# A change to a kernel

A Trainium2 kernel in raw Bass. Each change is traced through the code before it is run; then its result is given, and at the end why.

## The inputs

From the reference program:

~~~python
D_MODEL = 1024
BATCH = 1
SEQ = 1024
DEPTH = 1
PLE_DIM = 256
RWKV_WIDTH = 512
RWKV_HEAD = 64
RWKV_HEADS = RWKV_WIDTH // RWKV_HEAD
DECAY_LORA = 64
AAA_LORA = 64
GATE_LORA = 128
GMLP_WIDTH = D_MODEL - RWKV_WIDTH
GMLP_HEADS = 8
GMLP_HEAD = GMLP_WIDTH // GMLP_HEADS
CHUNK = 128
D_FF = 2816
RMS_EPS = 1e-6
LN_EPS = 1e-5
GN_EPS = 64e-5
RWKV_COLS = 3 * RWKV_WIDTH + DECAY_LORA + AAA_LORA + GATE_LORA
IN_COLS = RWKV_COLS + 2 * GMLP_WIDTH
RWKV_SPLITS = (RWKV_WIDTH, 2 * RWKV_WIDTH, 3 * RWKV_WIDTH,
               3 * RWKV_WIDTH + DECAY_LORA, 3 * RWKV_WIDTH + DECAY_LORA + AAA_LORA)
kernel_name = 'hybrid_rwkv7_chunked_gmlp_macaron_ple'
~~~

The reference program's inputs, by name, type and shape:

~~~text
x: float32 [1, 1024, 1024]
p: float32 [1, 1, 1024, 256]
norm_ffn1: float32 [1, 1024]
ffn1_w1: float32 [1, 1024, 2816]
ffn1_w3: float32 [1, 1024, 2816]
ffn1_w2: float32 [1, 2816, 1024]
norm_mix: float32 [1, 1024]
w_in: float32 [1, 1024, 2816]
shift_mu: float32 [1, 1792]
rwkv_w0: float32 [1, 512]
rwkv_w_decay: float32 [1, 64, 512]
rwkv_a0: float32 [1, 512]
rwkv_w_aaa: float32 [1, 64, 512]
rwkv_w_gate: float32 [1, 128, 512]
rwkv_k_k: float32 [1, 512]
rwkv_k_a: float32 [1, 512]
rwkv_r_k: float32 [1, 8, 64]
rwkv_gn_g: float32 [1, 512]
rwkv_gn_b: float32 [1, 512]
sgu_ln_g: float32 [1, 512]
sgu_ln_b: float32 [1, 512]
sgu_w_s: float32 [1, 8, 128, 128]
sgu_b_s: float32 [1, 8, 128]
w_out: float32 [1, 1024, 1024]
norm_ffn2: float32 [1, 1024]
ffn2_w1: float32 [1, 1024, 2816]
ffn2_w3: float32 [1, 1024, 2816]
ffn2_w2: float32 [1, 2816, 1024]
norm_ple: float32 [1, 1024]
w_ple_gate: float32 [1, 1024, 1024]
w_ple: float32 [1, 256, 1024]
norm_final: float32 [1024]
~~~

## The kernel

This version passes the check below. Parts that the changes do not touch are left out, as marked.

~~~python
from contextlib import ExitStack
import numpy as np
import concourse.bass as bass
from concourse import mybir
F32 = mybir.dt.float32
F32R = mybir.dt.float32r
U32 = mybir.dt.uint32
ALU = mybir.AluOpType
ACT = mybir.ActivationFunctionType
AX_X = mybir.AxisListType.X
P = 128
NB = 512
# ... lines 13 to 19 left out
        self.name, self.iters, self.body, self.first = name, iters, body, first_unit
# ... lines 21 to 30 left out
def build(nc, io, out):
    x, p = io["x"], io["p"]
    T, D = x.shape[1], x.shape[2]
    F = io["ffn1_w1"].shape[2]
    KD = D // P
    HALVES = T // NB
# ... lines 37 to 40 left out
    IN_COLS = io["w_in"].shape[2]
    assert D == UNIT and HALVES == 2 and FT % 2 == 0 and IN_COLS % (2 * P) == 0
    stages, unit = {}, 0
    for name, iters, body, ring, start, raw_ring, width in (
        ("ffn1", FT // 2, 6, SPLIT_SLOTS, 0, RAW_SLOTS, UNIT),
        ("w_in", IN_COLS // P // 2, 2, 2, 0, 2, UNIT),
        ("w_out", KD // 2, 2, 2, 0, 2, UNIT),
        ("ffn2", FT // 2, 6, SPLIT_SLOTS, 2, RAW_SLOTS, UNIT),
# ... lines 49 to 59 left out
    ZT = IN_COLS // P
# ... lines 61 to 63 left out
    with ExitStack() as ctx:
# ... lines 65 to 70 left out
        hT = sb("hT", [P, KD, T])
# ... lines 72 to 83 left out
        NORMS = ("ffn1", "mix", "ffn2", "ple", "final")
# ... lines 85 to 98 left out
        sq = sb("sq", [P, 4, NB])
# ... lines 100 to 105 left out
        with ExitStack() as ffn_phase:
# ... lines 107 to 109 left out
            hid = sb("hid", [P, 2, NB], F32, ffn_phase)
# ... lines 111 to 117 left out
        assert HALVES * NB == T
# ... lines 119 to 215 left out
        raw_ready = {n: [sem(f"raw_ready_{n}{i}") for i in range(s.raw_ring)] for n, s in stages.items()}
        high_done = sem("high_done")
        w_split = sem("w_split")
        w_free = sem("w_free")
        const_ready = sem("const_ready")
        made = sem("made")
        x_ready = [sem(f"x_ready{i}") for i in range(TT // 2)]
        x_turned = sem("x_turned")
        vecs_turned = sem("vecs_turned")
        vecs_ready = sem("vecs_ready")
        x_used_act = sem("x_used_act")
        x_used_dve = sem("x_used_dve")
        tiles = HALVES * KD
        SUMMED_BY_POOL = ("ffn1", "mix", "ple")
        NORM_PER = dict(squared=tiles, summed=tiles, spread=HALVES, rooted=HALVES, inverted=HALVES,
                        high=tiles, ready=tiles)
        norm = {k: sem(f"norm_{k}") for k in NORM_PER}
# ... lines 233 to 242 stand in the diff
                      ("up", "scaled", "silued", "banks_free", "product", "high", "hid_ready", "down", "added")}
        pT = {k: sem(f"p_{k}") for k in ("loaded", "turned", "high", "ready")}
        gate = {k: sem(f"gate_{k}") for k in ("done", "scaled", "sigmoid", "product", "added")}
        gain_ready = sem("gain_ready")
        fin = {k: sem(f"result_{k}") for k in ("turned", "copied", "stored0", "stored1", "stored2", "stored3")}
        def items(last):
            return [(0, 0), (1, 0), (0, 1), (1, 1)] if last else [(0, 0), (0, 1), (1, 0), (1, 1)]
        def frees(m, last):
            return (1 if m >= 2 else 0) if last else m % 2
        if True:
            win = {k: sem(f"w_in_{k}") for k in ("done", "copied")}
            z_stored = [sem("z_stored0"), sem("z_stored1")]
            mix_consts = sem("mix_consts")
            mix_made = sem("mix_made")
            ws_turned = sem("ws_turned")
            ws_placed = sem("ws_placed")
            y_high = sem("y_high")
# ... lines 260 to 264 left out
            z_scratch = nc.dram_tensor("z_scratch", (ZT * P, T + 1), F32, kind="Internal").ap()
            PER = dict(
# ... lines 267 to 270 left out
                v_norm=1, v_affine=2, mixed=1, mixed_b=1, sgu=1,
# ... lines 272 to 280 left out
        io_w = {"ffn1": ("ffn1_w1", "ffn1_w3", "ffn1_w2"), "ffn2": ("ffn2_w1", "ffn2_w3", "ffn2_w2")}
# ... lines 282 to 290 left out
        def _(sp):
# ... lines 292 to 300 left out
            def load_u_and_v(c):
                sp.dma_start(gc[:], z_scratch[SHIFTED * P:ZT * P, bass.ds(c * C + 1, C)]
                             .rearrange("(k p) c -> p k c", p=P)).then_inc(ev["g_loaded"], 16)
            def load_chunk(c):
# ... lines 305 to 307 left out
                if isinstance(c, int):
                    for j in range(2):
                        sp.wait_ge(z_stored[j], 16 * (1 + ZT // 2))
                sp.wait_ge(ev["sgu"], at("sgu", c - 1))
                load_u_and_v(c)
            for s in stages.values():
                if s.name == "w_out":
                    for j in range(2):
                        sp.wait_ge(z_stored[j], 16 * (1 + SHIFTED // 2))
# ... lines 317 to 319 left out
                with sp.Fori(0, s.iters) as i:
                    for j in range(s.body):
                        u = i * s.body + (s.first + j)
                        sp.wait_ge(w_split, u + (1 + RAW_SLOTS - s.raw_ring))
                        slot = s.raw_at(j)
                        dst = raw[:, slot:slot + UNIT]
# ... lines 326 to 330 left out
                        if s.name == "gate":
                            sp.dma_start(
                                raw[:, slot + UNIT:slot + s.unit].rearrange("p (k c) -> p k c", c=P),
# ... lines 334 to 337 left out
                sp.wait_ge(fin[f"stored{t}"], 16 * (TT // 4))
        @block.gpsimd
        def _(pool):
            pool.sem_inc(w_split, RAW_SLOTS)
            pool.memset(ident[:], 0.0).then_inc(made, 1)
            pool.memset(ones[:], 1.0).then_inc(made, 1)
            pool.memset(inv_width[:], 1.0 / D).then_inc(made, 1)
            pool.memset(zero[:], 0.0).then_inc(made, 1)
            pool.memset(neg_half[:], -0.5).then_inc(made, 1)
            pool.memset(rms_eps[:], 1e-6).then_inc(made, 1)
            pool.wait_ge(made, 6)
            pool.affine_select(out=ident[:], in_=ident[:], compare_op=ALU.not_equal, fill=1.0,
                               base=0, pattern=[[-1, P]], channel_multiplier=1).then_inc(made, 1)
            if True:
                for k, n in PER.items():
                    pool.sem_inc(ev[k], 2 * n)
            NORM_OF = {"ffn1": "ffn1", "w_in": "mix", "gate": "ple"}
            def norm_part(name):
# ... lines 356 to 361 stand in the diff
                        else:
                            pool.wait_ge(norm["summed"], in_norm(name, "summed", n))
                            pool.tensor_tensor(sums[:, h, :], sums[:, h, :], sq[:, n % 4, :],
                                               ALU.add).then_inc(norm["summed"], 1)
            def mix_constants():
                pool.wait_ge(ffn["ffn1"]["added"], 4 + stages["ffn1"].iters * 2 * KD)
                pool.memset(zout[:, :, 0:1], 0.0).then_inc(mix_made, 1)
                pool.wait_ge(mix_consts, 16 * MIX_CONSTS)
                rk = VECTORS["rwkv_r_k"]
                pool.tensor_tensor(rk_heads[:], vecs[:, rk:rk + KR].unsqueeze(2).to_broadcast([P, KR, 2]),
                                   head_cols.unsqueeze(1).to_broadcast([P, KR, 2]),
                                   ALU.mult).then_inc(mix_made, 1)
                ka = VECTORS["rwkv_k_a"]
                pool.tensor_tensor(ka_rest[:], ones[:].to_broadcast([P, KR]), vecs[:, ka:ka + KR],
                                   ALU.subtract).then_inc(mix_made, 1)
            def shift(c, tiles, k):
                n = tiles.stop - tiles.start
                mu0 = VECTORS["shift_mu"]
                mu = vecs[:, mu0 + tiles.start:mu0 + tiles.stop].unsqueeze(2).to_broadcast([P, n, C])
                pool.tensor_tensor(zs[:, tiles, :], zc[:, tiles, 0:C], zc[:, tiles, 1:C + 1],
                                   ALU.subtract).then_inc(ev["shifted"], 1)
                pool.wait_ge(ev["shifted"], at("shifted", c, k + 1))
                pool.tensor_tensor(zs[:, tiles, :], zs[:, tiles, :], mu, ALU.mult).then_inc(ev["shifted"], 1)
                pool.wait_ge(ev["shifted"], at("shifted", c, k + 2))
                pool.tensor_tensor(zs[:, tiles, :], zs[:, tiles, :], zc[:, tiles, 1:C + 1],
                                   ALU.add).then_inc(ev["shifted"], 1)
            def wide(name, k=KR):
                v = VECTORS[name]
                return vecs[:, v:v + k].unsqueeze(2).to_broadcast([P, k, C])
            def pool_lora(c):
                pool.wait_ge(ev["z_loaded"], at("z_loaded", c))
                pool.wait_ge(ev["a_raw"], at("a_raw", c - 1))
                shift(c, slice(LORA, SHIFTED), 0)
            def pool_v_rs(c):
                pool.wait_ge(ev["v_ve"], at("v_ve", c))
                pool.tensor_tensor(v_rs[:], v_mv[:, 1:2], neg_half[:], ALU.pow).then_inc(ev["v_rs"], 1)
            def pool_front(c, first=False):
                pool.wait_ge(ev["nat_turned"], at("nat_turned", c - 1))
                pool.wait_ge(ev["pr_ready"], at("pr_ready", c - 1))
                pool.wait_ge(ev["k_ready"], at("k_ready", c - 1))
                shift(c, slice(0, LORA), 3)
# ... lines 403 to 410 stand in the diff
                pool.tensor_tensor(kkT[:], kz, wide("rwkv_k_k"), ALU.mult).then_inc(ev["kk_raw"], 1)
                pool.wait_ge(ev["kk_raw"], at("kk_raw", c, 1))
                pool.tensor_tensor(tmpT[:], kkT[:], kkT[:], ALU.mult).then_inc(ev["kk_raw"], 1)
                if not first:
                    pool_v_rs(c)
# ... lines 416 to 421 stand in the diff
                pool.tensor_tensor(kpT[:], kpT[:], ka_rest[:].unsqueeze(2).to_broadcast([P, KR, C]),
                                   ALU.add).then_inc(ev["kp"], 1)
                pool.wait_ge(ev["kp"], at("kp", c, 2))
                pool.tensor_tensor(kpT[:], kpT[:], kz, ALU.mult).then_inc(ev["kp"], 1)
# ... lines 426 to 433 stand in the diff
                pool.tensor_tensor(vn[:], vn[:], ln_b[:], ALU.add).then_inc(ev["v_affine"], 1)
            def head_wide(x):
                return x.unsqueeze(2).to_broadcast([P, G, HD])
            def heads(x):
                return x.rearrange("p (h d) -> p h d", d=HD)
            def pool_tail(c, par):
                pool.wait_ge(ev["var"], at("var", c))
                pool.tensor_tensor(var[:], var[:], neg_half[:].to_broadcast([P, G]), ALU.pow).then_inc(ev["y_rs"], 1)
                pool.wait_ge(ev["y_rs"], at("y_rs", c))
                pool.tensor_tensor(heads(yc[:]), heads(yc[:]), head_wide(var[:]), ALU.mult).then_inc(ev["y_fin"], 1)
                for k, (op, other) in enumerate(((ALU.mult, gn_g), (ALU.add, gn_b), (ALU.add, bv),
                                                 (ALU.mult, g_nat[par]))):
                    pool.wait_ge(ev["y_fin"], at("y_fin", c, k + 1))
                    pool.tensor_tensor(yc[:], yc[:], other[:], op).then_inc(ev["y_fin"], 1)
            def pool_rest(c, par, first, last):
                if not last:
                    pool_lora(c + 1)
# ... lines 451 to 507 left out
        def _(pe):
            pe.sem_inc(w_free, SPLIT_SLOTS)
# ... lines 510 to 513 left out
            def half(h):
                return slice(h * NB, (h + 1) * NB)
            def turn_vecs():
                pe.wait_ge(const_ready, 16 * len(VECTORS))
                pe.transpose(psum[:, 0, 0:n_rows], vec_rows[:], ident[0:n_rows, 0:n_rows]).then_inc(vecs_turned, 1)
            def turn_x(h):
                for t in range(h * (TT // 2), (h + 1) * (TT // 2)):
                    if t % 2 == 0:
                        pe.wait_ge(x_ready[t // 2], 16)
                    for q in range(2):
                        if t >= 2:
                            pe.wait_ge(x_used_dve if q == 0 else x_used_act, t - 1)
                        for k in range(4):
                            m = pe.transpose(psum[:, 4 + 2 * (t % 2) + q, k * P:(k + 1) * P],
                                             xs[:, t, (4 * q + k) * P:(4 * q + k + 1) * P], ident[:])
                        m.then_inc(x_turned, 1)
            def spread_sums(name, h):
                if name == "ffn1" and h == 0:
                    pe.wait_ge(x_used_dve, TT)
                    pe.wait_ge(x_used_act, TT)
                if name in ("mix", "ple"):
                    s = ffn["ffn1" if name == "mix" else "ffn2"]
# ... lines 536 to 541 stand in the diff
                          start=True, stop=True).then_inc(norm["spread"], 1)
            def ready(name, h, k):
                pe.wait_ge(norm["ready"], in_norm(name, "ready", h * KD + k + 1))
            def ffn_products(name, st):
                s = ffn[name]
                pe.sem_inc(s["banks_free"], 2)
                pe.sem_inc(s["added"], 4)
                def group(i, first):
                    for f in range(2):
                        for h in range(HALVES):
                            for w in range(2):
                                u = 2 * f + w
                                if h == 0:
                                    pe.wait_ge(w_split, i * 6 + (st.first + u + 1 + RAW_SLOTS))
                                bank = 2 * h + w
                                if w == 0:
                                    pe.wait_ge(s["banks_free"], i * 4 + (2 * f + h + 1))
                                for k in range(KD):
                                    if first and f == 0 and w == 0:
                                        ready(name, h, k)
                                    m = products(psum[:, bank, :], st.split_at(u) + k * P,
                                                 aH[:, k, half(h)], aL[:, k, half(h)],
# ... lines 564 to 576 stand in the diff
                        pe.wait_ge(s["hid_ready"], i * 4 + (3 + h))
                        for d in range(KD):
                            bank = 4 + (h * KD + d) % 4
                            pe.wait_ge(s["added"], i * (2 * KD) + (h * KD + d + 1))
                            for f in range(2):
                                m = products(psum[:, bank, :], st.split_at(4 + f) + d * P,
                                             hidH[:, f, half(h)], hidL[:, f, half(h)],
                                             f == 0, f == 1)
                            m.then_inc(s["down"], 1)
                group(0, True)
                with pe.Fori(1, st.iters) as i:
                    group(i, False)
            def turn_p():
                pe.wait_ge(pT["loaded"], 16)
                for t in range(TT):
                    if t >= 2:
                        pe.wait_ge(pT["ready"], t - 1)
                    for k in range(KP):
# ... lines 595 to 597 left out
            def gate_products(st):
                pe.sem_inc(gate["added"], 2)
                def group(i, first, last):
                    for m, (j, h) in enumerate(items(last)):
# ... lines 602 to 604 left out
                        for k in range(KD):
                            if first and j == 0:
                                ready("ple", h, k)
                            products(psum[:, 2 * (m % 2), :], w + k * P, aH[:, k, half(h)],
                                     aL[:, k, half(h)], k == 0, k == KD - 1)
                        for k in range(KP):
                            mm_ = products(psum[:, 2 * (m % 2) + 1, :], w + UNIT + k * P,
                                           pTH[:, k, half(h)], pTL[:, k, half(h)],
                                           k == 0, k == KP - 1)
                        mm_.then_inc(gate["done"], 1)
                        if first and j == 0:
                            spread_sums("ple", h)
# ... lines 617 to 622 left out
            def result_sums(h):
                pe.wait_ge(tile_summed, in_tiles("final", tiles - (2 if h == 0 else 0)))
# ... lines 625 to 627 left out
                m.then_inc(norm["spread"], 1)
            def turn_result():
                pe.wait_ge(norm["rooted"], in_norm("final", "rooted", 1))
                for t in range(TT):
                    if t == TT // 2:
                        result_sums(1)
                    for q in range(2):
# ... lines 635 to 637 left out
                        for k in range(4):
                            m = pe.transpose(psum[:, bank, k * P:(k + 1) * P],
                                             hT[:, 4 * q + k, t * P:(t + 1) * P], ident[:])
                        m.then_inc(fin["turned"], 1)
            def w_in_products(st):
                pe.sem_inc(win["copied"], 4)
                def group(i, first):
                    for j in range(2):
                        pe.wait_ge(w_split, i * 2 + (st.first + j + 1 + RAW_SLOTS))
                        for h in range(HALVES):
                            n = 2 * j + h
                            pe.wait_ge(win["copied"], i * 4 + (n + 1))
                            for k in range(KD):
                                if first and j == 0:
                                    ready("mix", h, k)
                                m = products(psum[:, n, :], st.split_at(j) + k * P, aH[:, k, half(h)],
                                             aL[:, k, half(h)], k == 0, k == KD - 1)
                            m.then_inc(win["done"], 1)
                            if first and j == 0:
                                spread_sums("mix", h)
# ... lines 658 to 662 left out
            def w_out_products(st):
                pe.sem_inc(w_out_added, 4)
                def group(i, first, last):
                    for n, (j, h) in enumerate(items(first or last)):
                        pe.wait_ge(w_split, i * 2 + (st.first + j + 1 + RAW_SLOTS))
                        pe.wait_ge(w_out_added, i * 4 + (n + 1))
                        for k in range(KD):
                            if first and j == 0:
                                pe.wait_ge(y_split, h * KD + k + 1)
                            m = products(psum[:, n, :], st.split_at(j) + k * P, aH[:, k, half(h)],
                                         aL[:, k, half(h)], k == 0, k == KD - 1)
# ... lines 674 to 691 left out
            def head_at(slot):
                return 2 * (slot % 4) + slot // 4
# ... lines 694 to 697 left out
            def pe_front(piece, c, par, rwkv=True, sgu=True):
                if piece == 0 and rwkv:
# ... lines 700 to 710 left out
                if piece == 1 and rwkv:
# ... lines 712 to 717 left out
                if piece == 1 and sgu:
                    pe.wait_ge(ev["gelu"], at("gelu", c))
                    pe.wait_ge(ev["sgu"], at("sgu", c - 1))
# ... lines 721 to 724 left out
                if piece == 2 and rwkv:
# ... lines 726 to 730 left out
                if piece == 3 and rwkv:
# ... lines 732 to 736 left out
                if piece == 4 and sgu:
# ... lines 738 to 741 left out
                if piece == 5 and rwkv:
# ... lines 743 to 757 left out
            def pe_rest(c, par, first, last):
# ... lines 759 to 797 left out
                for slot in range(G):
                    h = head_at(slot)
                    mm(psum[:, 6 + h % 2, cols(h // 2)], pr[rows(h), h // 2, 0, :], state[rows(h), h // 2, :],
                       slot % 4 == 0, False)
                for slot in range(G):
                    h = head_at(slot)
                    m = mm(psum[:, 6 + h % 2, cols(h // 2)], mq[:, slot, 0, :], v_nat[:, cols(h)],
                           False, slot % 4 == 3)
                m.then_inc(ev["gmk"], 1)
                for lev in range(LEVELS):
# ... lines 808 to 821 left out
                    if not last:
                        pe_front(lev, c + 1, 1 - par)
# ... lines 824 to 836 left out
                for slot in range(G):
                    h = head_at(slot)
                    m = mm(psum[:, h % 2, cols(h // 2)], xq[:, slot, 0, :], gv[:, cols(h)])
# ... lines 840 to 847 left out
                for slot in range(G):
                    h = head_at(slot)
                    m = mm(psum[:, 4 + h % 2, cols(h // 2)], xq[:, slot, 1, :], u_nat[:, cols(h)],
                           False, slot % 4 == 3)
                m.then_inc(ev["y_raw"], 1)
            def turn_b_and_k(c):
                pe.wait_ge(ev["b_ready"], at("b_ready", c))
                pe.wait_ge(ev["k_ready"], at("k_ready", c))
                for bank, src in ((2, bT), (3, kT)):
                    for k in range(KR):
                        m = pe.transpose(psum[:, bank, k * P:(k + 1) * P], src[:, k, :], ident[:])
                    m.then_inc(ev["nat_turned"], 1)
            def pe_outputs_start(pr):
                for slot in range(G):
                    h = head_at(slot)
                    mm(psum[:, 4 + h % 2, cols(h // 2)], pr[rows(h), h // 2, 1, :], state[rows(h), h // 2, :],
                       slot % 4 == 0, False)
                for slot in range(G):
                    h = head_at(slot)
                    mm(psum[:, 4 + h % 2, cols(h // 2)], mq[:, slot, 1, :], v_nat[:, cols(h)], False, False)
                for h in range(G):
                    mm(psum[rows(h), 7, (h // 2) * HD:(h // 2 + 1) * HD], k_nat[:, cols(h)], v_nat[:, cols(h)],
                       h < 2, False)
# ... lines 871 to 880 stand in the diff
                    for b in range(2):
                        pe_rest(i * 2 + (1 + b), 1 - b, False, False)
                pe_rest(CHUNKS - 1, 1, False, True)
            pe.wait_ge(made, 7)
            turn_x(0)
            turn_vecs()
            ffn_products("ffn1", stages["ffn1"])
            w_in_products(stages["w_in"])
            pe_mix()
            w_out_products(stages["w_out"])
            ffn_products("ffn2", stages["ffn2"])
            gate_products(stages["gate"])
            turn_result()
        @block.scalar
        def _(act):
            def half(h):
                return slice(h * NB, (h + 1) * NB)
            def load_x():
# ... lines 899 to 912 left out
            def place_x(h):
                for t in range(h * (TT // 2), (h + 1) * (TT // 2)):
                    act.wait_ge(x_turned, 2 * t + 2)
                    act.activation(hT[:, 4:8, t * P:(t + 1) * P],
                                   psum[:, 4 + 2 * (t % 2) + 1, :].rearrange("p (k c) -> p k c", c=P),
                                   ACT.Copy).then_inc(x_used_act, 1)
            def high(name, gain, h, k):
                act.activation(aH[:, k, half(h)], hT[:, k, half(h)], ACT.Copy,
                               scale=vecs[:, gain + k:gain + k + 1]).then_inc(norm["high"], 1)
            def square(name, h, k):
                n = h * KD + k
                if n >= 4:
                    act.wait_ge(norm["summed"], in_norm(name, "summed", n - 3))
                act.activation(sq[:, n % 4, :], hT[:, k, half(h)], ACT.Square).then_inc(norm["squared"], 1)
            def highs(name, gain, h, final, squares=True):
                for k in range(KD):
                    final(h, k)
                    high(name, gain, h, k)
                    if squares:
                        square(name, h, k)
            def root(name, h):
                act.wait_ge(norm["spread"], in_norm(name, "spread", h + 1))
                act.activation(rs[:, h, :], psum[:, 4 + h, :], ACT.Sqrt, bias=rms_eps[:]).then_inc(norm["rooted"], 1)
            def hidden(name, st):
                s = ffn[name]
                def group(i, first):
                    for f in range(2):
                        for h in range(HALVES):
# ... lines 941 to 946 left out
                            act.activation(hidH[:, f, half(h)], hid[:, h, :], ACT.Copy).then_inc(s["high"], 1)
# ... lines 948 to 959 left out
            def gate_sigmoid(st):
                act.wait_ge(ffn["ffn2"]["added"], 4 + st_ffn2.iters * 2 * KD)
# ... lines 962 to 973 left out
            def load_mix_consts():
                act.wait_ge(ffn["ffn1"]["added"], 4 + stages["ffn1"].iters * 2 * KD)
# ... lines 976 to 989 left out
            def store_z(st):
                for j in range(2):
                    act.sem_inc(z_stored[j], 16)
                act.wait_ge(mix_made, 1)
                with act.Fori(0, st.iters) as i:
                    for j in range(2):
                        act.wait_ge(z_stored[j], i * 16 + 16)
                        act.sem_inc(zout_free, 1)
                        act.wait_ge(win["copied"], i * 4 + (4 + 2 * j + 2))
                        act.dma_start(z_scratch[bass.ds(i * 2 * P + j * P, P), :],
                                      zout[:, j, :]).then_inc(z_stored[j], 16)
# ... lines 1001 to 1007 left out
            def act_front(piece, c, par):
                if piece == 0:
# ... lines 1010 to 1019 left out
                if piece == 1:
# ... lines 1021 to 1023 left out
                if piece == 2:
# ... lines 1025 to 1030 left out
                    def tiles(x):
                        return x.rearrange("p (b k) c -> p b k c", k=2)
                    act.activation(tiles(e_in[:]), incl, ACT.Exp).then_inc(ev["exps"], 1)
                    act.activation(tiles(e_ex[:]), excl, ACT.Exp).then_inc(ev["exps"], 1)
                    act.activation(tiles(e_neg[:]), incl, ACT.Exp, scale=-1.0).then_inc(ev["exps"], 1)
# ... lines 1036 to 1092 left out
            def act_mix():
                act_inputs(0)
                for piece in range(6):
                    act_front(piece, 0, 0)
                    if piece == 1:
# ... lines 1098 to 1102 left out
                act_rest(CHUNKS - 1, 1, False, True)
                act.wait_ge(ev["y_placed"], at("y_placed", CHUNKS - 2))
                act.wait_ge(ev["sgu"], at("sgu", CHUNKS - 1))
                act.wait_ge(ev["y_raw"], at("y_raw", CHUNKS - 1))
                for h in range(HALVES):
                    if h == 1:
                        act_place_y(CHUNKS - 1)
                        act.wait_ge(ev["y_placed"], at("y_placed", CHUNKS - 1))
                    for k in range(KD):
                        act.activation(aH[:, k, half(h)], y_out[:, k, half(h)], ACT.Copy).then_inc(y_high, 1)
            load_x()
            act.wait_ge(made, 7)
            g = VECTORS["norm_ffn1"]
            for h in range(HALVES):
                place_x(h)
                if h == 0:
                    act.wait_ge(vecs_ready, 1)
                act.wait_ge(x_used_dve, (h + 1) * (TT // 2))
# ... lines 1121 to 1129 stand in the diff
            load_mix_consts()
            for h in range(HALVES):
                root("mix", h)
            store_z(stages["w_in"])
            act_mix()
            act.dma_start(p_rows[:], p[0, 0].rearrange("(t q) c -> q t c", q=P)).then_inc(pT["loaded"], 16)
            split_p()
            n = 4 * (stages["w_out"].iters - 1) + 4
            for h in range(HALVES):
                highs("ffn2", VECTORS["norm_ffn2"], h,
                      lambda h, k: k == 0 and act.wait_ge(w_out_added, n + 2 * h + 2), squares=False)
            hidden("ffn2", stages["ffn2"])
            st_ffn2 = stages["ffn2"]
            for h in range(HALVES):
                highs("ple", VECTORS["norm_ple"], h, after_adds("ffn2", st_ffn2))
            gate_sigmoid(stages["gate"])
            for h in range(HALVES):
                act.wait_ge(norm["spread"], in_norm("final", "spread", h + 1))
                c = h * (TT // 2)
                act.activation(rstd[:, c:c + TT // 2], psum[:, 4 if h == 0 else 0, 0:TT // 2], ACT.Sqrt,
                               bias=rms_eps[:]).then_inc(norm["rooted"], 1)
            for t in range(1, TT, 2):
                store_result(act, t)
        @block.vector
        def _(dve):
            def half(h):
                return slice(h * NB, (h + 1) * NB)
            def place_x(h):
                for t in range(h * (TT // 2), (h + 1) * (TT // 2)):
                    dve.wait_ge(x_turned, 2 * t + 1)
                    dve.tensor_copy(hT[:, 0:4, t * P:(t + 1) * P],
                                    psum[:, 4 + 2 * (t % 2), :].rearrange("p (k c) -> p k c", c=P)
                                    ).then_inc(x_used_dve, 1)
            def low(name, h, k):
                gain = VECTORS["norm_" + name] + k
                dve.wait_ge(norm["high"], in_norm(name, "high", h * KD + k + 1))
# ... lines 1166 to 1172 stand in the diff
                    return
                dve.tensor_tensor(sq[:, slot, :], hk, hk, ALU.mult).then_inc(tile_squared, 1)
                dve.wait_ge(tile_squared, n + in_tiles(name, 0))
                dve.wait_ge(tile_summed, n + in_tiles(name, -1))
                dve.tensor_tensor(sums[:, h, :], sums[:, h, :], sq[:, slot, :], ALU.add).then_inc(tile_summed, 1)
            def invert(name, h):
                dve.wait_ge(norm["rooted"], in_norm(name, "rooted", h + 1))
                dve.reciprocal(rs[:, h, :], rs[:, h, :]).then_inc(norm["inverted"], 1)
                dve.wait_ge(norm["inverted"], in_norm(name, "inverted", h + 1))
            def hidden_and_adds(name, st, next_norm):
                s = ffn[name]
                def group(i, first, last):
                    for f in range(2):
                        for h in range(HALVES):
                            n = 2 * f + h
                            dve.wait_ge(s["up"], i * 4 + (n + 1))
                            if first and f == 0:
                                invert(name, h)
                            dve.tensor_tensor(silu[:, h, :], psum[:, 2 * h, :], rs[:, h, :],
                                              ALU.mult).then_inc(s["scaled"], 1)
                            if h == 1:
                                dve.sem_inc(w_free, 2)
                            dve.tensor_tensor(hid[:, h, :], psum[:, 2 * h + 1, :], rs[:, h, :],
# ... lines 1196 to 1198 left out
                            dve.tensor_tensor(hid[:, h, :], silu[:, h, :], hid[:, h, :],
                                              ALU.mult).then_inc(s["product"], 1)
                            dve.wait_ge(s["high"], i * 4 + (n + 1))
                            dve.tensor_tensor(hidL[:, f, half(h)], hid[:, h, :],
                                              hidH[:, f, half(h)].bitcast(F32),
                                              ALU.subtract).then_inc(s["hid_ready"], 1)
                    for h in range(HALVES):
                        for d in range(KD):
                            n = h * KD + d
                            dve.wait_ge(s["down"], i * (2 * KD) + (n + 1))
                            if n == 2 * KD - 1:
                                dve.sem_inc(w_free, 2)
                            dve.wait_ge(s["added"], i * (2 * KD) + (n + 1))
                            dve.scalar_tensor_tensor(out=hT[:, d, half(h)], in0=psum[:, 4 + n % 4, :],
                                                     scalar=0.5, in1=hT[:, d, half(h)],
# ... lines 1214 to 1222 left out
            def scale_z(st):
                def group(i, first):
                    for j in range(2):
                        dve.wait_ge(zout_free, i * 2 + (j + 1))
                        for h in range(HALVES):
                            n = 2 * j + h
                            dve.wait_ge(win["done"], i * 4 + (n + 1))
                            if h == 1:
                                dve.sem_inc(w_free, 1)
# ... lines 1232 to 1246 left out
            def gate_adds(st):
                def group(i, first, last):
                    for m, (j, h) in enumerate(items(last)):
                        s = silu[:, m % 2, :]
                        dve.wait_ge(gate["done"], i * 4 + (m + 1))
                        if frees(m, last):
                            dve.sem_inc(w_free, frees(m, last))
# ... lines 1254 to 1260 left out
                        hk = hT[:, bass.ds(i * 2 + j, 1), half(h)].rearrange("p a c -> p (a c)")
                        dve.tensor_tensor(hk, hk, s, ALU.add).then_inc(gate["added"], 1)
                        dve.wait_ge(gate["added"], i * 4 + (m + 3))
                        sum_square("final", i * 4 + (m + 1), hk, m, h, first and j == 0)
# ... lines 1265 to 1268 left out
            def scale_result():
                dve.wait_ge(gain_ready, 16)
                for t in range(TT):
                    if t % (TT // 2) == 0:
                        n = 1 + t // (TT // 2)
                        dve.wait_ge(norm["rooted"], in_norm("final", "rooted", n))
                        dve.reciprocal(rstd[:, t:t + TT // 2], rstd[:, t:t + TT // 2]).then_inc(norm["inverted"], 1)
                        dve.wait_ge(norm["inverted"], in_norm("final", "inverted", n))
# ... lines 1277 to 1291 left out
            def dve_front(piece, c, par, rwkv=True, sgu=True):
                kz, rz = zs[:, KR:2 * KR, :], zs[:, 0:KR, :]
                bank7 = psum[:, 7, :].rearrange("p (k c) -> p k c", c=P)
                if piece == 0 and rwkv:
# ... lines 1296 to 1298 left out
                if piece == 1 and sgu:
# ... lines 1300 to 1306 left out
                if piece == 2 and rwkv:
                    dve.wait_ge(ev["kk_sums"], at("kk_sums", c))
                    dve.tensor_scalar(kk_rn[:], psum[:, 6, 0:G], 1e-24, None, ALU.max).then_inc(ev["kk_clamped"], 1)
                if piece == 2 and sgu:
# ... lines 1311 to 1313 left out
                if piece == 3 and rwkv:
# ... lines 1315 to 1322 left out
                if piece == 4 and rwkv:
# ... lines 1324 to 1329 left out
                if piece == 4 and sgu:
# ... lines 1331 to 1333 left out
                    dve.tensor_tensor(y_out[:, KR:2 * KR, bass.ds(c * C, C)], mixed[:], gc[:, 0:KR, :],
                                      ALU.mult).then_inc(ev["sgu"], 1)
                if piece == 5 and rwkv:
                    dve.wait_ge(ev["bonus_raw"], at("bonus_raw", c))
                    dve.tensor_copy(bonus[:, par, :], psum[:, 6, 0:G]).then_inc(ev["bonus"], 1)
            def dve_rest(c, par, first, last):
# ... lines 1340 to 1362 left out
                for lev in range(LEVELS):
                    for g in range(2):
                        n = 2 * lev + g
                        dve.wait_ge(ev["delta"], at("delta", c, n + 1))
                        dve.sem_inc(delta_seen, 1)
# ... lines 1368 to 1371 left out
                    if not last:
                        dve_front(lev, c + 1, 1 - par)
# ... lines 1374 to 1388 left out
                                  ALU.add).then_inc(ev["mean"], 1)
                dve.wait_ge(ev["mean"], at("mean", c, 1))
                dve.tensor_scalar(mean[:], mean[:], 1.0 / HD, None, ALU.mult).then_inc(ev["mean"], 1)
                dve.wait_ge(ev["mean"], at("mean", c))
                if not first:
                    dve.wait_ge(ev["y_turned"], at("y_turned", c - 1))
                for e in range(2):
                    m = dve.tensor_tensor(yc[:].rearrange("p (k e d) -> p e k d", e=2, d=HD)[:, e],
                                          psum[:, 4 + e, 0:NB // 2].rearrange("p (k d) -> p k d", d=HD),
                                          mean[:, e * KR:(e + 1) * KR].unsqueeze(2).to_broadcast([P, KR, HD]),
                                          ALU.subtract)
                m.then_inc(ev["yc"], 1)
                if last:
                    dve_variance(c)
            def dve_variance(c):
                dve.wait_ge(ev["ysq"], at("ysq", c))
                dve.tensor_reduce(var[:], ysq[:].rearrange("p (h d) -> p h d", d=HD), AX_X, ALU.add
                                  ).then_inc(ev["var"], 1)
# ... lines 1407 to 1416 stand in the diff
                    for b in range(2):
                        dve_rest(i * 2 + (1 + b), 1 - b, False, False)
                dve_rest(CHUNKS - 1, 1, False, True)
            def add_w_out(st):
                def y_low(h):
                    for k in range(KD):
                        dve.wait_ge(y_high, h * KD + k + 1)
                        dve.tensor_tensor(aL[:, k, half(h)], y_out[:, k, half(h)],
                                          aH[:, k, half(h)].bitcast(F32), ALU.subtract).then_inc(y_split, 1)
                def group(i, first, last):
                    for n, (j, h) in enumerate(items(first or last)):
                        dve.wait_ge(w_out_done, i * 4 + (n + 1))
                        if frees(n, first or last):
                            dve.sem_inc(w_free, frees(n, first or last))
                        hk = hT[:, bass.ds(i * 2 + j, 1), half(h)].rearrange("p a c -> p (a c)")
                        dve.tensor_tensor(hk, hk, psum[:, n, :], ALU.add).then_inc(w_out_added, 1)
                        dve.wait_ge(w_out_added, i * 4 + (n + 5))
                        sum_square("ffn2", i * 4 + (n + 1), hk, n, h, first and j == 0)
                        if first and n == 0:
                            y_low(1)
                        if last and n == 1:
                            for k in range(KD):
                                low("ffn2", 0, k)
                y_low(0)
                group(0, True, False)
                with dve.Fori(1, st.iters - 1) as i:
                    group(i, False, False)
                split_p()
                group(st.iters - 1, False, True)
                for k in range(KD):
                    low("ffn2", 1, k)
            for h in range(HALVES):
                place_x(h)
                if h == 0:
                    dve.wait_ge(vecs_turned, 1)
                    dve.tensor_copy(vecs[:], psum[:, 0, 0:n_rows]).then_inc(vecs_ready, 1)
                    dve.wait_ge(vecs_ready, 1)
# ... lines 1454 to 1459 stand in the diff
            add_w_out(stages["w_out"])
            hidden_and_adds("ffn2", stages["ffn2"], "ple")
            gate_adds(stages["gate"])
            scale_result()
_INS = ['x', 'p', 'norm_ffn1', 'ffn1_w1', 'ffn1_w3', 'ffn1_w2', 'norm_mix', 'w_in', 'shift_mu',
        'rwkv_w0', 'rwkv_w_decay', 'rwkv_a0', 'rwkv_w_aaa', 'rwkv_w_gate', 'rwkv_k_k', 'rwkv_k_a',
        'rwkv_r_k', 'rwkv_gn_g', 'rwkv_gn_b', 'sgu_ln_g', 'sgu_ln_b', 'sgu_w_s', 'sgu_b_s', 'w_out',
        'norm_ffn2', 'ffn2_w1', 'ffn2_w3', 'ffn2_w2', 'norm_ple', 'w_ple_gate', 'w_ple', 'norm_final']
def shape_constants(P=128, levels=6):
    row, col = np.arange(P)[:, None], np.arange(P)[None, :]
    mid = row <= P // 2 - 1
    unit = -np.exp(np.float32(-0.5))
    incl, excl = (row <= col), (row < col)
    pairs = (row // 2 == col // 2) & excl
    head = np.stack([np.arange(P) < P // 2, np.arange(P) >= P // 2], axis=1)
    parts = [unit * (incl.astype(np.float32) - mid), unit * (excl.astype(np.float32) - mid),
             row > col, pairs, incl, excl, incl, head]
# ... lines 1477 to 1495 left out
~~~

## The check

Each version is built for the chip and then run in the instruction-level simulator with its race detector on. The run must end, and the outputs must be finite and agree with the reference within bounds. A version can fail by a data race, a semaphore race, a deadlock, NaN or inf, wrong values, a read of memory that it has not written, or a refusal by the build. The simulator fills memory that was never written with NaN and refuses most reads of bytes that still belong to an earlier tile.

## Change 1, to the kernel above

~~~diff
--- before.py
+++ after.py
@@ -233,10 +233,11 @@
         tile_squared = sem("tile_squared")
         tile_summed = sem("tile_summed")
         def in_tiles(name, count):
-            return ("ffn2", "final").index(name) * tiles + count
+            return {"ffn1": 0, "ffn2": KD, "final": KD + tiles}[name] + count
         def in_norm(name, k, count):
-            order = SUMMED_BY_POOL if k in ("squared", "summed") else NORMS
-            return order.index(name) * NORM_PER[k] + count
+            if k in ("squared", "summed"):
+                return max(SUMMED_BY_POOL.index(name) * tiles - KD, 0) + count
+            return NORMS.index(name) * NORM_PER[k] + count
         ffn = {}
         for n in ("ffn1", "ffn2"):
             ffn[n] = {k: sem(f"{n}_{k}") for k in
@@ -356,6 +357,8 @@
                 for h in range(HALVES):
                     for k in range(KD):
                         n = h * KD + k
+                        if name == "ffn1" and h == 1:
+                            continue
                         pool.wait_ge(norm["squared"], in_norm(name, "squared", n + 1))
                         if k == 0:
                             pool.tensor_copy(sums[:, h, :], sq[:, n % 4, :]).then_inc(norm["summed"], 1)
@@ -403,8 +406,6 @@
                 pool.wait_ge(ev["shifted"], at("shifted", c))
                 if first:
                     pool.wait_ge(win["copied"], 4 + 2 * ZT)
-                    for j in range(2):
-                        pool.wait_ge(z_stored[j], 16 * (1 + ZT // 2))
                 pool.wait_ge(ev["kk_unit"], at("kk_unit", c - 1))
                 pool.wait_ge(ev["b_ready"], at("b_ready", c - 1))
                 kz, rz = zs[:, KR:2 * KR, :], zs[:, 0:KR, :]
@@ -416,6 +417,8 @@
                 pool.wait_ge(ev["kk_clamped"], at("kk_clamped", c))
                 pool.tensor_tensor(kk_rn[:], kk_rn[:], neg_half[:].to_broadcast([P, G]),
                                    ALU.pow).then_inc(ev["kk_rn"], 1)
+                if first:
+                    pool_v_rs(c)
                 pool.wait_ge(ev["a_ready"], at("a_ready", c))
                 pool.tensor_tensor(kpT[:], aT[:], wide("rwkv_k_a"), ALU.mult).then_inc(ev["kp"], 1)
                 pool.wait_ge(ev["kp"], at("kp", c, 1))
@@ -426,8 +429,6 @@
                 pool.wait_ge(ev["kp"], at("kp", c))
                 pool.wait_ge(ev["bonus_raw"], at("bonus_raw", c - 1))
                 pool.tensor_tensor(rkT[:], rz, kpT[:], ALU.mult).then_inc(ev["rk"], 1)
-                if first:
-                    pool_v_rs(c)
                 pool.wait_ge(ev["v_norm"], at("v_norm", c))
                 pool.tensor_tensor(vn[:], vn[:], ln_g[:], ALU.mult).then_inc(ev["v_affine"], 1)
                 pool.wait_ge(ev["v_affine"], at("v_affine", c, 1))
@@ -536,6 +537,8 @@
                     pe.wait_ge(s["added"], 4 + FT // 2 * 2 * KD)
                 if name == "ffn2":
                     pe.wait_ge(tile_summed, in_tiles(name, tiles))
+                elif name == "ffn1" and h == 1:
+                    pe.wait_ge(tile_summed, in_tiles(name, KD))
                 else:
                     pe.wait_ge(norm["summed"], in_norm(name, "summed", (h + 1) * KD))
                 pe.matmul(psum[:, 4 + h, :], inv_width[:].to_broadcast([P, P]), sums[:, h, :],
@@ -564,13 +567,15 @@
                                                  k == 0, k == KD - 1)
                                 if w == 1:
                                     m.then_inc(s["up"], 1)
-                                elif first and name == "ffn1" and f == 0 and h == 0:
-                                    turn_x(1)
+                                elif first and name == "ffn1" and f == 0:
+                                    if h == 0:
+                                        turn_x(1)
+                                    else:
+                                        spread_sums(name, 0)
                             if first and f == 0 and name != "ffn1":
                                 spread_sums(name, h)
                             if first and f == 0 and name == "ffn1" and h == 1:
-                                for half_ in range(HALVES):
-                                    spread_sums(name, half_)
+                                spread_sums(name, 1)
                     for f in range(2):
                         pe.wait_ge(w_split, i * 6 + (st.first + 4 + f + 1 + RAW_SLOTS))
                     for h in range(HALVES):
@@ -871,10 +876,8 @@
             def pe_mix():
                 pe.wait_ge(ws_placed, 2)
                 pe.wait_ge(mix_made, 3)
-                for piece in range(6):
-                    pe_front(piece, 0, 0, sgu=False)
-                for piece in range(6):
-                    pe_front(piece, 0, 0, rwkv=False)
+                for piece, rwkv in ((0, True), (1, True), (2, True), (1, False), (3, True), (5, True), (4, False)):
+                    pe_front(piece, 0, 0, rwkv, not rwkv)
                 pe.wait_ge(mix_made, 4)
                 pe_rest(0, 0, True, False)
                 with pe.Fori(0, CHUNKS // 2 - 1) as i:
@@ -1121,9 +1124,8 @@
                 act.wait_ge(x_used_act, (h + 1) * (TT // 2))
                 for k in range(KD):
                     high("ffn1", g, h, k)
-            for h in range(HALVES):
-                for k in range(KD):
-                    square("ffn1", h, k)
+            for k in range(KD):
+                square("ffn1", 0, k)
             hidden("ffn1", stages["ffn1"])
             for h in range(HALVES):
                 highs("mix", VECTORS["norm_mix"], h, after_adds("ffn1", stages["ffn1"]))
@@ -1166,7 +1168,7 @@
                 dve.scalar_tensor_tensor(out=aL[:, k, half(h)], in0=hT[:, k, half(h)],
                                          scalar=vecs[:, gain:gain + 1], in1=aH[:, k, half(h)].bitcast(F32),
                                          op0=ALU.mult, op1=ALU.subtract).then_inc(norm["ready"], 1)
-            def sum_square(name, n, hk, slot, h, first):
+            def sum_square(name, n, hk, slot, h, first, sq=sq):
                 if first:
                     dve.sem_inc(tile_squared, 1)
                     dve.tensor_tensor(sums[:, h, :], hk, hk, ALU.mult).then_inc(tile_summed, 1)
@@ -1407,10 +1409,9 @@
                 dve.wait_ge(ev["var"], at("var", c, 1))
                 dve.tensor_scalar(var[:], var[:], 1.0 / HD, 64e-5, ALU.mult, ALU.add).then_inc(ev["var"], 1)
             def dve_mix():
-                for piece in range(6):
-                    dve_front(piece, 0, 0, sgu=False)
-                for piece in range(6):
-                    dve_front(piece, 0, 0, rwkv=False)
+                for piece, rwkv in ((0, True), (2, True), (1, False), (3, True), (2, False), (4, True), (5, True),
+                                    (4, False)):
+                    dve_front(piece, 0, 0, rwkv, not rwkv)
                 dve.wait_ge(mix_made, 4)
                 dve_rest(0, 0, True, False)
                 with dve.Fori(0, CHUNKS // 2 - 1) as i:
@@ -1454,6 +1455,8 @@
                 dve.wait_ge(x_used_act, (h + 1) * (TT // 2))
                 for k in range(KD):
                     low("ffn1", h, k)
+            for k in range(KD):
+                sum_square("ffn1", k + 1, hT[:, k, half(1)], k % 2, 1, k == 0, hid)
             hidden_and_adds("ffn1", stages["ffn1"], "mix")
             scale_z(stages["w_in"])
             dve_mix()
~~~

### Trace

**Step 1. Hunks in order.**
1. `in_tiles` gains "ffn1" at 0, "ffn2" moves to KD, "final" to KD+tiles. `in_norm` for "squared"/"summed" drops KD from the later norms.
2. Pool `norm_part` skips ffn1, h=1.
3. `pool_front` with `first` drops two `z_stored` waits before the write of `kkT`.
4. `pool_v_rs(c)` moves from after `rk` to after `kk_rn`.
5. `spread_sums` for ffn1, h=1 waits on `tile_summed`.
6. ffn1's spread of h=0 moves between the w=0 and w=1 products of h=1. It writes bank 4, between the products in banks 2 and 3.
7. `pe_mix` reorders the first chunk's pieces.
8. ScalarE squares only half 0 of ffn1.
9. `sum_square` takes its scratch as a parameter.
10. `dve_mix` reorders its pieces.
11. VectorE sums the squares of ffn1's half 1, with `hid` as scratch.

**Step 2. Counts.** D=1024 gives KD=8, and tiles=16. VectorE now raises `tile_summed` 8 times in ffn1, 16 in ffn2 and 16 in final. The offsets are 0, 8 and 24, which agree; `spread_sums("ffn2")` waits for 8+16=24, and `result_sums` for 38 and 40. For "squared" and "summed", ffn1 gives 8 increments, mix starts at 16-8=8, ple at 32-8=24. ScalarE issues 8, 16, 16 squares and Pool matches them, so each wait names the right increment.

**Step 3. `sum_square` in ffn1, by hand.** k=0: `sem_inc(tile_squared, 1)`, then `sums[:, 1, :]` is written and `tile_summed` becomes 1. k=1: `hid[:, 1]` is written, `tile_squared` becomes 2; the waits are 2 and 1, then the add makes `tile_summed` 2. k=2: `hid[:, 0]`, waits 3 and 2. k=3 rewrites `hid[:, 1]`, whose reader (the k=1 add) was waited for at k=2. k=7 writes slot 1, waits 8 and 7, and the add gives 8. Read-after-write and slot reuse on the same engine both have semaphores; for the read-after-write, the Trainium skill (VectorE, the DRAIN section) says that the DRAIN alone does not make it safe. `hid` is `[P, 2, NB]`, so slots 0 and 1 are in range, and every read follows a write.

**Step 4. Is half 1 of `hT` complete before VectorE reads it?** VectorE waits for `x_used_act` at 8 for ScalarE's tiles. For its own tiles 0 to 3 it prints no direct wait. However, `low("ffn1", 1, k)` waits for `norm["high"]`, and ScalarE issues those highs after `act.wait_ge(x_used_dve, (h + 1) * (TT // 2))`. The chain through ScalarE orders its own copies.

**Step 5. Can the hidden phase overwrite `hid` too early?** The k=6 add on slot 0 is waited for at k=7. The k=7 add on slot 1 raises `tile_summed` to 8; the PE waits for that before spreading h=1, ScalarE's `root` waits for the spread, and `invert(name, 1)` waits for `rooted` before `hid[:, 1, :]` is written. The same chain covers `sums[:, 1, :]` against mix's Pool copy, which follows ffn1's adds. `hid` lies in `ffn_phase`; the allocation lines are left out, but every `xs` tile has been turned by this time (`x_used_act` at 8 implies `x_turned` at 16).

**Step 6. PE order in ffn1.** h=0 w=0, `turn_x(1)`, h=0 w=1 with `up`, h=1 w=0, spread 0, h=1 w=1 with `up`, spread 1. Does spread 0 block anything it needs? It needs `x_used_*` at 8 and `summed` at 8. ScalarE squares half 0 after its highs of half 1, which need nothing of the PE later than `turn_x(1)`, already issued. Pool adds them; square n=4 waits for `summed` 1, n=7 for 4. VectorE reaches its sums after the lows without waiting for `up`. No cycle appears. Bank 4 was last read by the x placements, covered by the waits of TT. Banks 2 and 3 are separate from 4 and 5, so `first_mm` in bank 4 clears nothing of the open products. `m` is reassigned by `products` before `m.then_inc(s["up"], 1)`.

**Step 7. `sq=sq`.** The default binds the outer tensor when the function is defined; ffn2 and final pass no seventh argument and keep the old scratch. ScalarE's n=4 to 7 use slots 0 to 3; mix's squares follow ffn1's adds, hence `summed` 8. That reuse is ordered.

**Step 8. Are all pieces of the first chunk still issued?** PE bodies printed: 0, 1, 2, 3, 5 for rwkv, 1 and 4 for sgu. The new list has all seven. VectorE bodies: 0, 2, 3, 4, 5 rwkv and 1, 2, 4 sgu; all eight are listed.

**Step 9. Does the new order deadlock?** Pool issues `kk_raw`, waits for `kk_clamped`, issues `kk_rn`, then waits for `v_ve`. VectorE issues piece 2 rwkv (`kk_clamped`) before piece 1 sgu, where `v_ve` presumably arises. PE issues 2 rwkv, then 1 sgu, which waits for `gelu`. In a later chunk Pool asks for `v_ve` even before `kk_clamped`, so `v_ve` does not need `kp` there. ScalarE's order is untouched. `rk` comes after `v_rs` and before the `v_norm` wait; PE piece 5 precedes piece 4 sgu, and VectorE issues 2 sgu before 4 sgu. No cycle on the printed lines; the bodies are left out.

**Step 10. PSUM in the new order.** Could PE 1 sgu share a bank with 2 or 3 rwkv? Its bank is in left-out lines. Formerly 1 sgu followed 5 rwkv with `gelu` and `sgu` of c-1 as its printed waits, whereas later chunks put it before 2 rwkv. Waits that serve both orders suggest a bank apart, but 3 rwkv now runs between 1 sgu and VectorE's 2 sgu, and `kk_rn` no longer follows `v_ve`. This stays open; the printed lines show no conflict.

**Step 11. The removed `z_stored` waits.** They covered DMA reads of `zout` and writes of `z_scratch`. The load of `gc` still has SP's own `sp.wait_ge(z_stored[j], 16 * (1 + ZT // 2))`. For SBUF, `kkT`, `tmpT` and `kk_rn` are now written after `win["copied"]` only, which says nothing of DMA completion. Whether any shares bytes with `zout` is decided in left-out allocation lines. `kpT` and `rkT` come after `v_ve`, which presumably comes from `gc` and so follows the stores.

**Step 12. Weighing.** Nothing printed fails. The riskiest new access is `hid` as scratch, closed by `invert`'s wait on `rooted`. The residual risks, both a data race, are `kkT` over `zout` and the bank of 1 sgu against 3 rwkv. A pass is the forecast.

Verdict before the run: it passes the check (chance of passing: 66 in 100).

### Result

The version passed the check.

## Why change 1 passed

A near version failed with a semaphore race:

~~~text
SemaphoreRace: Activation (I-5662) increments semaphore 126:norm_squared from 8 to 16 and is not ordered after Pool (I-466)'s wait for it >= 5, which can be met by Activation (I-5655) (incremented it to 5) and also by this update: on hardware the wait may pass after either.
~~~

From that version to this one:

~~~diff
--- before.py
+++ after.py
@@ -236,6 +236,7 @@
             return {"ffn1": 0, "ffn2": KD, "final": KD + tiles}[name] + count
         def in_norm(name, k, count):
-            order = SUMMED_BY_POOL if k in ("squared", "summed") else NORMS
-            return order.index(name) * NORM_PER[k] + count
+            if k in ("squared", "summed"):
+                return max(SUMMED_BY_POOL.index(name) * tiles - KD, 0) + count
+            return NORMS.index(name) * NORM_PER[k] + count
         ffn = {}
         for n in ("ffn1", "ffn2"):
@@ -358,5 +359,4 @@
                         n = h * KD + k
                         if name == "ffn1" and h == 1:
-                            pool.sem_inc(norm["summed"], 1)
                             continue
                         pool.wait_ge(norm["squared"], in_norm(name, "squared", n + 1))
@@ -1127,5 +1127,4 @@
             for k in range(KD):
                 square("ffn1", 0, k)
-            act.sem_inc(norm["squared"], KD)
             hidden("ffn1", stages["ffn1"])
             for h in range(HALVES):
~~~

The place most easily broken is the count on `norm["squared"]`. ScalarE now squares only half 0 of ffn1, so 8 increments are missing against the old 16.

The near version filled the gap with `act.sem_inc(norm["squared"], KD)` right after the squares. The message names it: the jump "from 8 to 16" is not ordered after Pool's wait for >= 5, nor, as a sequencer op, after every square that this wait counts, so either update may meet that wait. The Trainium skill's PSUM page agrees: a semaphore op runs on the sequencer once earlier instructions are dispatched, not completed. Pool could then read `sq[:, n % 4, :]` before its square lands. Pool's filler increments on `summed` are not named in the message; not run alone.

This version issues no filler. `max(SUMMED_BY_POOL.index(name) * tiles - KD, 0) + count` starts mix at 8 and ple at 24, so each step is one square's own completion. The next increment, to 9, is mix's first square. It comes behind `after_adds("ffn1", ...)` (body left out). ffn1's adds follow `invert`, hence `rooted`, `spread`, and PE's wait for `summed` at 8, which only follows Pool's waits up to 8. The rule comes from the message, backed by the page.

On a chip. No chip run of this version is shown, and a pass in the simulator leaves that open.

The trace in hindsight. The forecast was right. Step 2 decided it by recounting the offsets 8 and 24. It did not ask whether a later increment could meet an earlier wait; step 7 touches that only for `sq`.

Step 11 is false in "says nothing of DMA completion": the last copies wait for `zout_free` 21 and 22, raised after `z_stored[j]` reaches 176, so 10 of 11 stores per slot are done. Only the last pair was open.

Step 10 is false in "`kk_rn` no longer follows `v_ve`": in the first chunk the old code also put `pool_v_rs(c)` after `kk_rn`.

Steps 9, 10 and 11 rested on left-out bodies, banks and allocations. The pass shows no race or deadlock there in the simulator.

To carry over. When a change drops some of a semaphore's increments, check whether the later counts are re-based or padded with a bulk `sem_inc`. A pad must be ordered, for every earlier wait that it could satisfy, after that wait or after the increments that the wait counts.
